# A change to a kernel

A Trainium2 kernel in Tile. Each change is traced through the code before it is run; then its result is given, and at the end why.

## The inputs

From the reference program:

~~~python
D_MODEL = 2048
BATCH = 1
SEQ = 256
DEPTH = 1
HEAD_DIM = 128
N_HEADS_SB = (D_MODEL // HEAD_DIM) // 2
N_HEADS_DSA = (D_MODEL // HEAD_DIM) - N_HEADS_SB
SB_WIDTH = N_HEADS_SB * HEAD_DIM
DSA_WIDTH = N_HEADS_DSA * HEAD_DIM
IDX_HEADS = 16
IDX_DIM = 64
TOPK_MAX = 256
ROPE_THETA = 500000.0
ROPE_FRACTION = 4
D_FF = 5504
CONV_WIDTH = 3
Q_BLOCK = 128
EPS = 1e-6
NEG_BIG = -1e30
COL_SIZES = (
    SB_WIDTH, SB_WIDTH, SB_WIDTH,
    DSA_WIDTH, HEAD_DIM, HEAD_DIM,
    IDX_HEADS * IDX_DIM, IDX_DIM,
    IDX_HEADS,
)
IN_COLS = sum(COL_SIZES)
SPLIT_POINTS = tuple(int(v) for v in np.cumsum(COL_SIZES)[:-1])
_first_inputs = first_inputs
_narrow_inputs = first_inputs
DEPTH_2 = 2
CHUNK = 64
A_HEADS = 6
A_DIM = A_HEADS * HEAD_DIM
B_HEADS = 6
B_Q_LORA = 512
B_KV_LORA = 256
B_NOPE = 128
B_ROPE = 64
B_V = 128
B_DIM = B_HEADS * B_V
ROPE_THETA_2 = 10000.0
C_HEADS = 4
C_QK = 64
C_V = 2 * C_QK
C_DIM = C_HEADS * C_V
REL_BUCKETS = 32
REL_MAX_DIST = 128
def setup_inputs(seed=0):
    out = dict(first_inputs(seed))
    for name, value in second_inputs(seed + 1).items():
        if name != "x":
            out[name + "_2"] = value
    return out
def setup_inputs(seed=0):
    import zlib
    import numpy as np
    out = dict(_drawn_inputs(seed))
    spreads = {}
    factors = {'norm_g_2': 8.0,
     'b_forget_2': 4.833,
     'mla_q_norm_g_2': 8.0,
     'w_uq_2': 4.701,
     'mla_kv_norm_g_2': 8.0,
     'w_ukv_2': 3.452,
     'lambda_q1_2': 8.0,
     'lambda_k1_2': 8.0,
     'lambda_q2_2': 64.0,
     'lambda_k2_2': 64.0,
     'diff_subln_g_2': 8.0,
     'rel_bias_2': 2.907,
     'final_norm_g_2': 8.795}
    for name, (base, spread) in spreads.items():
        noise = np.random.default_rng([zlib.crc32(name.encode()), seed]).standard_normal(out[name].shape)
        drawn = base * np.exp(spread * noise) if base else spread * noise
        out[name] = __import__('jax').numpy.asarray(drawn.astype(out[name].dtype))
    for name, factor in factors.items():
        out[name] = (out[name] * factor).astype(out[name].dtype)
    return out
~~~

## The kernel

This version passes the check below. Parts that the changes do not touch are left out, as marked.

~~~python
import math
from collections import deque
import numpy as np
import concourse.bass as bass
import concourse.tile as tile
from concourse import mybir
from concourse._compat import with_exitstack
F32 = mybir.dt.float32
F32R = mybir.dt.float32r
I32 = mybir.dt.int32
AF = mybir.ActivationFunctionType
ALU = mybir.AluOpType
AX = mybir.AxisListType
D = 2048
T = 256
P = 128
KD = D // P
D_FF = 5504
NFF = D_FF // P
FF_CHUNKS = ((0, 15), (15, 14), (29, 14))
TOPK = 64
NIN1 = 5456
EPS = 1e-6
NEG = -1e30
MARK = -3e38
BIG = 3e38
A_H, B_H, C_H = 6, 6, 4
IN_SIZES = (768, 768, 768, 6, 768, 512, 256, 64, 768, 512, 512, 512, 512)
IN_OFF = [0]
for _n in IN_SIZES:
    IN_OFF.append(IN_OFF[-1] + _n)
(O_AQ, O_AK, O_AV, O_AF, O_AG, O_CQ, O_CKV, O_KR, O_BG, O_DQ, O_DK, O_DV, O_DG, NIN2) = IN_OFF
COLUMNS = (
    ("c", 16), ("norm1_g", 16), ("b_ada", 96), ("sb_norm_g", 8), ("dsa_norm_g", 8), ("norm2_g", 16), ("final_norm_g", 16), ("norm_g_2", 32),
    ("mla_q_norm_g_2", 8), ("mla_kv_norm_g_2", 4), ("diff_subln_g_2", 2), ("final_norm_g_2", 16), ("conv_w0", 86), ("conv_w1", 86), ("conv_w2", 86), ("conv_b", 86),
)
TWO_PI = 2.0 * math.pi
LN_SET = "natural_log_exp_and_others"
CST = {}
LANES = 3
RAW, AHEAD, HIGH_AHEAD = 7, 4, 3
GAP = {"diff": 2, "sb": 1}
ADA_FIFO = 3
ADA_PARTS = (0, 1, 2, 4, 8, 12, 16)
ADA_ENGINES = "TTTPTTPPPTTTTT"
ADA_STEPS = ((0, 6, 8), (6, 17, 16), (17, 31, 16), (31, 46, 16), (46, 88, 60))
# ... lines 47 to 53 stand in the diff
H2_TILES = (0, 4, 5, 8)
LEAD_IN, LEAD_FF = 4, 9
T5_AT = 180
def _t5_bucket(rel):
    n = np.abs(rel)
    base = np.where(rel > 0, 16, 0)
    edges = (8, 12, 16, 23, 32, 46, 64, 91)
    large = 7 + sum((n >= e).astype(np.int64) for e in edges)
    return base + np.where(n < 8, n, large)
def _constants():
    cols = []
    def put(name, a):
        full = np.zeros((P, a.shape[1]), np.float32)
        full[: a.shape[0]] = a
        CST[name] = (sum(c.shape[1] for c in cols), a.shape[1])
        cols.append(full)
    i = np.arange(P)
    put("ident", np.eye(P, dtype=np.float32))
    put("ntri", np.where(i[:, None] >= i[None, :], -1.0, 0.0))
    put("st01", (i[:, None] < i[None, :]).astype(np.float32))
    put("stneg", np.where(i[:, None] < i[None, :], 0.0, NEG))
    put("causal", np.concatenate([np.zeros((P, P)), np.where(i[None, :] <= i[:, None], 0.0, NEG)], 1))
    put("chunk", np.concatenate([np.zeros((P, P)), np.where(i[None, :] // 64 <= i[:, None] // 64, 0.0, NEG)], 1))
    def swap(width, rot):
        m = np.zeros((P, P), np.float32)
        for b in range(0, P, width):
            for j in range(rot):
                m[b + (j + rot // 2) % rot, b + j] = 1.0
        return m
    dup = np.concatenate([np.eye(64), np.eye(64)], 1)
    pix, pb = swap(64, 16), swap(64, 64)
    put("perm1", np.concatenate([np.pad(dup, ((0, 64), (0, 0))), np.pad(np.concatenate([pix[:64, :64]] * 2, 1), ((0, 64), (0, 0)))], 1))
    put("perm2", np.concatenate([pb, np.pad(dup, ((0, 64), (0, 0))), np.pad(np.concatenate([pb[:64, :64]] * 2, 1), ((0, 64), (0, 0)))], 1))
    def freq(width, rot, theta):
        half = rot // 2
        f = (np.float64(theta) ** (-np.arange(half) / half)).astype(np.float32)
        col, sign = np.zeros((P, 1), np.float32), np.zeros((P, 1), np.float32)
        for b in range(0, P, width):
            col[b : b + half, 0] = f
            col[b + half : b + rot, 0] = f
            sign[b : b + half, 0] = -1.0
            sign[b + half : b + rot, 0] = 1.0
        return col, sign
    fds, sds = freq(128, 32, 500000.0)
    fix, six = freq(64, 16, 500000.0)
    put("freq", np.concatenate([fds, fix, sds, six], 1))
    fb, sb = freq(64, 64, 10000.0)
    ang = (np.arange(T, dtype=np.float32)[None, :] * fb).astype(np.float32).astype(np.float64)
    put("rope2", np.concatenate([np.cos(ang), np.sin(ang) * sb], 1))
    onehot = np.zeros((32, 384), np.float32)
    rel = np.arange(-255, 128)
    onehot[_t5_bucket(rel), np.arange(383)] = 1.0
    put("onehot", onehot)
    return np.ascontiguousarray(np.concatenate(cols, 1).astype(np.float32))
class Lane:
    def __init__(self, psum, pool, n):
        self.psum, self.pool, self.n = psum, pool, n
    def ps(self, which, shape):
        return self.psum.tile(shape, F32, tag=f"l{self.n}{which}", name=f"l{self.n}{which}")
    def sb(self, tag, shape, dt=F32):
        return self.pool.tile(shape, dt, tag=f"l{self.n}_{tag}", name=f"l{self.n}_{tag}")
class Side:
    def __init__(self, lanes):
        self.lanes = lanes
        self.run = [None] * len(lanes)
        self.wait = deque()
# ... lines 120 to 124 left out
        self.open = {}
    def spawn(self, group, fn, after=()):
        self.open[group] = self.open.get(group, 0) + 1
        if group == "ada":
            self.wait.appendleft((group, fn, after))
        else:
            self.wait.append((group, fn, after))
    def pick(self, n):
        for j, (group, fn, after) in enumerate(self.wait):
            if self.tick >= self.next.get(group, 0) and not any(self.open.get(a, 0) for a in after):
# ... lines 135 to 140 left out
    def resume(self, n):
# ... lines 142 to 145 left out
        except StopIteration:
            self.run[n] = None
            self.open[group] -= 1
# ... lines 149 to 169 left out
    def drain(self, *groups):
        while any(self.open.get(g, 0) for g in groups):
# ... lines 172 to 175 left out
        while any(r is not None for r in self.run) or self.wait:
            self.advance()
            self.late()
class Step:
# ... lines 180 to 195 left out
    def views(self, raw, split):
        at, k0, out = 0, 0, []
        whole = all(n == T for _, n, _ in self.parts)
        for kc, n in [(sum(k for k, _, _ in self.parts), T)] if whole else [(k, n) for k, n, _ in self.parts]:
            out.append((raw[:, at : at + kc * n].rearrange("p (k n) -> p k n", n=n), split[:, k0 : k0 + kc, :n]))
            at, k0 = at + kc * n, k0 + kc
        return out
@with_exitstack
def kernel_body(ctx, tc, I, out, plan):
    nc = tc.nc
    cst = I["constants"]
    PE, ACT, DVE = nc.tensor, nc.scalar, nc.vector
    cp = ctx.enter_context(tc.tile_pool(name="cp", bufs=1))
    sp = ctx.enter_context(tc.tile_pool(name="sp", bufs=1))
    wp = ctx.enter_context(tc.tile_pool(name="wp", bufs=1))
# ... lines 211 to 214 left out
    side = Side([Lane(pp, lp, n) for n in range(LANES)])
    XT = cp.tile([P, KD, T], F32, name="XT")
    def slot(tag, name):
        return sp.tile([P, 2, T], F32, tag=tag if isinstance(tag, str) else f"s{tag}", name=name)
    class Act:
# ... lines 220 to 226 left out
        def H(self, k):
            return self.both(k)[:, 0, :]
        def L(self, k):
            return self.both(k)[:, 1, :]
    def b2(t, n=2):
        return t.unsqueeze(1).broadcast_to([t.shape[0], n, t.shape[1]])
    def ring(name, shape=(P, 2, T)):
        return lp.tile(list(shape), F32, tag="w", bufs=3, name=name)
# ... lines 235 to 254 left out
    def split(dst, src, scale=None):
        h, l = dst
        ACT.activation(h, src, AF.Copy) if scale is None else ACT.activation(h, src, AF.Identity, scale=scale)
        if scale is None:
            DVE.tensor_tensor(l, src, h.bitcast(F32), ALU.subtract)
        else:
            DVE.scalar_tensor_tensor(l, src, scale, h.bitcast(F32), op0=ALU.mult, op1=ALU.subtract)
    def rsqrt(L, dst, ms, n, pre=None, w=T):
# ... lines 263 to 268 left out
        ACT.activation(r, ms, AF.Ln, scale=1.0 / n, bias=EPSC)
        DVE.tensor_scalar(e, ms, -0.5 / n, -0.5 * EPS, op0=ALU.mult, op1=ALU.add)
        ACT.activation(r, r, AF.Exp, scale=-0.5)
        DVE.tensor_tensor(e, e, r, ALU.mult)
        DVE.tensor_tensor(e, e, r, ALU.mult)
        DVE.scalar_tensor_tensor(dst, e, 1.5, r, op0=ALU.add, op1=ALU.mult)
# ... lines 275 to 280 left out
    for j in range(0, KD, 4):
        nc.sync.dma_start(XT[:, j : j + 4, :], I["x"][:, j : j + 4, :])
    posi = sp.tile([P, T], I32, tag="m3l", name="posi")
    nc.gpsimd.dma_start(posi, bass.AP(tensor=I["positions"].tensor, offset=I["positions"].offset, ap=[[0, P], [1, T]]))
    MOD = cp.tile([P, 96], F32, name="MOD")
# ... lines 286 to 306 left out
    BLOCKS = [(f"k{k0}", k0 * P, D + k0 * P, (k1 - k0) * P) for k0, k1 in zip(ADA_PARTS, ADA_PARTS[1:])]
    BLOCKS += [(f"b{b}", 1024 * b, 1024 * b + 512, 512) for b in (4, 5)]
    BLOCKS += [(f"n{k0}", 3 * D + k0 * P, 4 * D + k0 * P, 512) for k0 in range(0, KD, 4)]
# ... lines 310 to 317 left out
    def ada_view(t, o0, o1, n):
        w = o1 - o0
        lo = o0 - o0 % w
        return t[:, lo : lo + 2 * w].rearrange("p (h c) -> p h c", h=2)[:, :, o0 - lo : o0 - lo + n]
# ... lines 322 to 326 left out
    def ada_finish(L, blk, acc):
# ... lines 328 to 337 left out
        dst, bias = (ada_view(t, blk[1] // P, blk[2] // P, 2 * nj).rearrange("p h (a j) -> p h a j", j=nj) for t in (MOD, col("b_ada", 0, 96)))
        src = ps.rearrange("p j (h a r) -> p h a j r", h=2, a=2)[:, :, :, :, 0]
        for h in range(2):
            DVE.tensor_tensor(dst[:, h], src[:, h], bias[:, h], ALU.add)
        yield
        ada_done.add(blk[0])
    def ada_on_pe(L, blk):
        w = blk[3]
        acc = L.ps("a", [P, w // 2])
        for k0 in range(0, KD, 1024 // w):
            while not (len(ada_fifo) > 1 and ada_fifo[1][3] + 1 <= ada["tick"]):
                yield
            for k in range(k0, k0 + 1024 // w, 512 // w):
# ... lines 351 to 355 left out
    def ada_eat(most=9):
        while most and ada_fifo and ada_fifo[0][3] + 1 <= ada["tick"]:
            most -= 1
            (blk, engine), k, raw, _ = ada_fifo[0]
            if engine == "P":
                if ada["busy"] is None and k == 0:
                    ada["busy"] = blk
                    side.spawn("ada", lambda L: ada_on_pe(L, blk))
# ... lines 364 to 368 left out
            if k == (1, nj - 1, 1):
                dst, bias = (ada_view(t, blk[1] // P, blk[2] // P, nj) for t in (MOD, col("b_ada", 0, 96)))
                DVE.tensor_tensor(dst, SUMS[:, :, :nj, 0], bias, ALU.add)
# ... lines 372 to 376 left out
            return wp.tile([P, 1024], F32, tag="raw", bufs=RAW, name="ada")
        tag, n = ("wl", 3) if ada["taken"] < 4 else ("wh", HIGH_AHEAD + 1)
        return wp.tile([P, 1024], F32, tag=tag, bufs=n, name="ada")
# ... lines 380 to 402 left out
    def mod(part, m):
        return MOD[:, part * 16 + m : part * 16 + m + 1]
    steps = []
    def mm_feature(ps, act, ks, n, first, last):
        blocks = [(m, min(P, n - m * P)) for m in range((n + P - 1) // P)]
        def go(wh, wl):
            order = [(j, m) for m in range(len(blocks)) for j in range(len(ks))] if last else [(j, m) for j in range(len(ks)) for m in range(len(blocks))]
            for j, m in order:
# ... lines 411 to 413 left out
                    for x, (a, b) in enumerate(((wh, act.H(k)), (wh, act.L(k)), (wl, act.H(k)))):
                        PE.matmul(o, a[:, j, wsl], b, start=first and j == 0 and m == 0 and x == 0,
                                  stop=last and j == len(ks) - 1 and x == 2, skip_group_check=True)
        return go
    def mm_halves(ps, act, ks, first, last):
        def go(wh, wl):
            order = [(j, m) for m in range(2) for j in range(len(ks))] if last else [(j, m) for j in range(len(ks)) for m in range(2)]
            for j, m in order:
                msl = slice(m * P, (m + 1) * P)
                end = last and j == len(ks) - 1
                PE.matmul(ps[0][m], wh[:, j, msl], act.both(ks[j]), start=first and j == 0, stop=False, skip_group_check=True)
                PE.matmul(ps[0][m][:, 1, :], wl[:, j, msl], act.H(ks[j]), start=False, stop=end, skip_group_check=True)
        return go
    def mm_token(ps, act, ks, n, first, last):
        def go(wh, wl):
            for j, k in enumerate(ks):
                for tt in range(2):
                    tsl = slice(tt * P, (tt + 1) * P)
                    for x, (a, b) in enumerate(((act.H(k), wh), (act.L(k), wh), (act.H(k), wl))):
                        PE.matmul(ps[0][:, tt, :n], a[:, tsl], b[:, j, :n],
                                  start=first and j == 0 and tt == 0 and x == 0,
                                  stop=last and j == len(ks) - 1 and x == 2, skip_group_check=True)
        return go
    def unit(loads, n, ks, act, evac, token=False, pre=None, kc=4, koff=0, pre_at=0, delay=0, halves=None):
        ps = [None]
        pieces = [ks[i : i + kc] for i in range(0, len(ks), kc)]
        for i, pk in enumerate(pieces):
            first, last = i == 0, i == len(pieces) - 1
            parts = [(len(pk), n, [(o, w, name, row + (pk[0] - koff) * P, c) for o, w, name, row, c in loads])]
            if halves:
                core = mm_halves(ps, act, pk, first, last)
            elif token:
                core = mm_token(ps, act, pk, n, first, last)
            else:
                core = mm_feature(ps, act, pk, n, first, last)
# ... lines 449 to 454 left out
            steps.append(Step(parts, mm, (lambda: evac(ps[0])) if last else None, pre if i == pre_at else None, delay))
    def mat(name, c0, n, row=0):
        return [(0, n, name, row, c0)]
    G = {}
    HALF = (Act("m", 0, 4), Act("a", 0, 0))
    MIX, H2 = Act("m"), Act("a")
# ... lines 461 to 468 left out
    def start_x():
        ps = side.lanes[-1].ps("b", [P, T])
        ada["tick"] += 1
        for j in range(4):
            x = [XT[:, 4 * j + 2 * h : 4 * j + 2 * h + 2, :] for h in range(2)]
            sq, more = ring("sq"), slot(f"a{5 + j % 2}h", "more")
# ... lines 475 to 481 left out
    def keep_busy(L, which, n, rhs=None):
        ps = L.ps(which, [P, T])
        for _ in range(n):
            PE.matmul(ps, ones, XT[:, 0, :] if rhs is None else rhs, start=True, stop=True)
    def ms_ps(L, acc, which="b"):
# ... lines 487 to 491 left out
    def rope_tables():
# ... lines 493 to 498 left out
        DVE.tensor_scalar(g, g, magic, None, op0=ALU.subtract)
# ... lines 500 to 509 left out
        for j in range(2):
            ACT.activation(COS1[:, j, :], g[:, j, :], AF.Sin, bias=HALFPI, scale=-1.0)
# ... lines 512 to 516 left out
    def h_tile(act, k, RS, a, sh, pool=False):
        t = ring("ht", (P, T))
        if pool:
            nc.gpsimd.tensor_tensor(t, XT[:, k, :], RS, ALU.mult)
            nc.gpsimd.tensor_scalar(t, t, a[:, k : k + 1], None, op0=ALU.mult)
        else:
            DVE.scalar_tensor_tensor(t, XT[:, k, :], a[:, k : k + 1], RS, op0=ALU.mult, op1=ALU.mult)
        b = mod(sh, k)
        ACT.activation(act.H(k), t, AF.Identity, bias=b)
        DVE.scalar_tensor_tensor(act.L(k), t, b, act.H(k).bitcast(F32), op0=ALU.add, op1=ALU.subtract)
    def acol(dst, lo, n, part, gname):
        DVE.scalar_tensor_tensor(dst[:, lo : lo + n], MOD[:, part * 16 + lo : part * 16 + lo + n], 1.0, col(gname, lo, n), op0=ALU.add, op1=ALU.mult)
# ... lines 529 to 543 left out
    def first_tile(k):
        x = xn[:, k, :]
        v = ring("hv", (P, T))
        a, b = a1[:, k : k + 1], mod(0, k)
        ACT.activation(HALF[0].H(k), x, AF.Identity, bias=b, scale=a)
        DVE.tensor_scalar(v, x, a, b, op0=ALU.mult, op1=ALU.add)
        DVE.tensor_tensor(HALF[0].L(k), v, HALF[0].H(k).bitcast(F32), ALU.subtract)
# ... lines 551 to 556 left out
    def rope_tile(L, s, perm, R, cos, sin, nt=2):
# ... lines 558 to 566 left out
        DVE.tensor_tensor(t[:R, :nt], src, b2(sin[:R], nt), ALU.mult)
        DVE.tensor_tensor(s[:R, :nt], s[:R, :nt], b2(cos[:R], nt), ALU.mult)
# ... lines 569 to 600 left out
    def indexer(L, qt):
# ... lines 602 to 604 left out
        for g in range(4):
            ps = [L.ps("ab"[j], [P, 2, T]) for j in range(2)]
            for m in range(2):
                for j in range(2):
                    po = 64 * j
                    PE.matmul(ps[j][:, m, :n], S[f"qix{g}"][po : po + 64, m, tsl], kix[po : po + 64, :n], start=True, stop=True)
# ... lines 611 to 635 left out
    def softmax(L, z, Pt, masks, scale, tag=""):
        mx = L.sb("mx" + tag, [P, 2])
        sm = L.sb("sm" + tag, [P, 2])
        for qt, (a, b) in enumerate(QS):
            DVE.tensor_tensor_reduce(Pt[:, a:b], z[:, a:b], masks[qt], -scale, BIG, ALU.add, ALU.min, mx[:, qt : qt + 1])
        for qt, (a, b) in enumerate(QS):
            ACT.activation(Pt[:, a:b], Pt[:, a:b], AF.Exp, bias=mx[:, qt : qt + 1], scale=-1.0, accum_out=sm[:, qt : qt + 1])
# ... lines 643 to 663 left out
    def merge(L, o, idx, g, acc, first):
        mix_pair(idx // 2)
        ACT.activation(MIX.H(idx), o, AF.Identity, scale=g)
        DVE.scalar_tensor_tensor(MIX.L(idx), o, g, MIX.H(idx).bitcast(F32), op0=ALU.mult, op1=ALU.subtract)
# ... lines 668 to 684 left out
    def dsa_head(L, h):
        z = L.ps("a", [P, 384])
        s = S[f"qds{h // 2}"]
        scores(z, [(s[:, h % 2, :], S["kvds"][:, 0, :])])
        yield True
        Pt = L.sb("t3", [P, 384])
        sel = selm.rearrange("p a b -> p (a b)")
        rc = softmax(L, z, Pt, (sel[:, 0:P], sel[:, P:]), P**-0.5)
        for qt, (a, b) in enumerate(QS):
            DVE.tensor_scalar(Pt[:, a:b], Pt[:, a:b], rc[:, qt : qt + 1], None, op0=ALU.mult)
        yield
        yield
        o = yield from pv(L, Pt, lambda tt: vds[:, tt, :])
        if done["d"] == 0:
            free.extend([f"m{j}{x}" for j in range(4) for x in "hl"])
        merge(L, o, 8 + h, col("dsa_norm_g", h), sqd, done["d"] == 0)
        done["d"] += 1
        done[h] = 1
        if done.get(h ^ 1):
            free.append(f"s{1 + h // 2}")
    def sb_head(L, h):
        z = L.ps("a", [P, 384])
        q, k = S[f"qsb{h // 2}"][:, h % 2, :], S[f"ksb{h // 2}"][:, h % 2, :]
        v = S[f"vsb{h // 2}"]
        hs = slice((h % 2) * P, (h % 2 + 1) * P)
        PE.matmul(z[:, 0:T], k[:, 0:P], q, start=True, stop=False, skip_group_check=True)
        PE.matmul(z[:, T:384], k[:, P:T], q[:, P:T], start=False, stop=False, skip_group_check=True)
        for a in (0, T):
            PE.matmul(z[:, a : a + P], ident, STNEG, start=False, stop=False, skip_group_check=True)
        yield True
        e = L.sb("t1", [P, 384])
        s = L.sb("t3", [P, 384])
        ACT.activation(e, z, AF.Abs)
        ACT.activation(e, e, AF.Exp, scale=-1.0)
        ACT.activation(e, e, AF.Ln, bias=ONE)
        DVE.scalar_tensor_tensor(s, z, 0.0, e, op0=ALU.max, op1=ALU.add)
        yield
        yield
        PE.matmul(z[:, 0:T], NTRI, s[:, 0:T], start=False, stop=False, skip_group_check=True)
        PE.matmul(z[:, P:T], NONE_, s[:, T:384], start=False, stop=False, skip_group_check=True)
        PE.matmul(z[:, T:384], NTRI, s[:, T:384], start=False, stop=True, skip_group_check=True)
        yield True
        w = L.sb("t2", [P, 384])
        ACT.activation(w, z, AF.Exp)
        yield
        o = L.ps("b", [P, T])
        PE.matmul(o, v[:, 0, hs], w[:, 0:T], start=True, stop=False, skip_group_check=True)
        PE.matmul(o[:, P:T], v[:, 1, hs], w[:, T:384], start=False, stop=True, skip_group_check=True)
        yield True
        merge(L, o, h, col("sb_norm_g", h), sqs, done["s"] == 0)
        done["s"] += 1
        done[8 + h] = 1
        if done.get(8 + (h ^ 1)):
            free.extend([f"s{5 + h // 2}", f"a{h // 2}l", f"a{h // 2}h"])
    def in_evac(name, i, first, last, how, scale=None, then=None):
        R = 80 if name == "small" else P
        nt = 1 if name == "small" else 2
        def ev(ps):
            if first:
                S[name] = slot(i, name)
            s = S[name][:R, :nt]
            f = scale if last and scale is not None else 1.0
            if how == "add":
                DVE.tensor_tensor(s, ps[:R, :nt], s, ALU.add)
            else:
                ACT.activation(s, ps[:R, :nt], AF.Copy, scale=f)
            if last and then:
                then()
        return ev
    def rope_now(name, perm, R, cos, sin, nt=2):
        def go():
            s, t = S[name][:R, :nt], ring("rot")[:R, :nt]
            DVE.stream_shuffle(t, s, perm)
            DVE.tensor_tensor(t, t, b2(sin[:R], nt), ALU.mult)
            DVE.tensor_tensor(s, s, b2(cos[:R], nt), ALU.mult)
            DVE.tensor_tensor(s, s, t, ALU.add)
        return go
    def h_part(L, lo, n):
        acol(a1, lo, n, 1, "norm1_g")
        yield
        for k in range(lo, lo + n):
            h_tile(HALF[k // 8], k, RS1, a1, 0)
            yield
    def after_qix():
        for qt in (1, 0):
            side.spawn("idx", lambda L, qt=qt: indexer(L, qt), after=("rix",))
    def after_qds():
        for h in range(8):
            side.spawn("dsa", lambda L, h=h: dsa_head(L, h), after=("rds", "idx"))
        side.spawn("rsd", lambda L: rs_o(L, sqd, RSd), after=("dsa",))
    def kvds_job():
        rope_now("kvds", SDS, 32, COSD, SIND, nt=1)()
        side.spawn("rds", vds_tok)
    def both(*fs):
        def go():
            for f in fs:
                f()
        return go
    class Whole:
        both = staticmethod(lambda k: HALF[k // 8].both(k))
        H = staticmethod(lambda k: HALF[k // 8].H(k))
        L = staticmethod(lambda k: HALF[k // 8].L(k))
    units = []
    def u(*args, **kw):
        units.append((args, kw))
    u("small", 5376, 80, "m0l", then=lambda: side.spawn("rix", small1))
    for j in range(4):
        then = rope_now(f"qix{j}", SIX, 96, COSI, SINI)
        u(f"qix{j}", 4352 + 256 * j, 256, f"m{j}h", then=both(then, after_qix) if j == 3 else then)
    u("kvds", 4096, 256, 0, then=kvds_job)
    for j in range(4):
        then = rope_now(f"qds{j}", SDS, 32, COSD, SIND)
        u(f"qds{j}", 3072 + 256 * j, 256, 1 + j, then=both(then, after_qds) if j == 3 else then)
    for j in range(4):
        u(f"ksb{j}", 1024 + 256 * j, 256, f"a{j}l")
        u(f"qsb{j}", 256 * j, 256, 5 + j, scale=P**-0.5)
        def heads(j=j):
            for h in (2 * j, 2 * j + 1):
                side.spawn("sb", lambda L, h=h: sb_head(L, h), after=("rix", "rds", "idx"))
            if j == 3:
                side.spawn("rss", lambda L: rs_o(L, sqs, RSs), after=("sb",))
        u(f"vsb{j}", 2048 + 256 * j, 256, f"a{j}h", then=heads, token=True)
    hstart = {}
    BANK_ALL = [("mm", 2), ("mm", 2)] + [(f"l{n}{x}", 1) for n in range(LANES) for x in "ab"]
    open_at = []
    def in_unit(n, k0, k1, how, bank, held, kc=4):
        (name, c0, w, i), kw = units[n][0], dict(units[n][1])
        first, last = k0 == 0, k1 == KD
        nt = (w + P - 1) // P
        R = min(w, P)
        token = kw.pop("token", False)
        end = n not in held if k0 == 0 else True
        ps = held.get(n) or [None]
        ev = in_evac(name, i, first or n in held, last, how, **kw)
        out = []
        def prep():
            ps[0] = pp.tile([P, 2, T], F32, tag=bank[0], bufs=bank[1], name=bank[0])
            if how == "put":
                ACT.copy(ps[0][:R], S[name][:R] if nt == 2 else b2(S[name][:R, 0, :]))
        for k in range(k0, k1, kc):
            ks = list(range(k, min(k + kc, k1)))
            start, stop = k == k0 and (k0 == 0 or how == "add"), k + kc >= k1 and end
            core = (mm_token if token else mm_feature)(ps, Whole, ks, w, start, stop)
            extra = None
            if w < P and stop:
                def extra(wh, k=ks[0]):
                    PE.matmul(ps[0][:R, 1, :], wh[:, 0, :R], Whole.H(k), start=False, stop=True, skip_group_check=True)
            def mm(wh, wl, core=core, extra=extra):
                core(wh, wl)
                if extra:
                    extra(wh)
            st = Step([(len(ks), w, [(0, w, W_IN, ks[0] * P, c0)])], mm, (lambda: ev(ps[0])) if stop else None,
                      prep=prep if k == k0 and bank else None)
            out.append(st)
        return out
    held, turn, at = {}, 0, 0
    for lo, hi, k0, k1, how in IN_PASSES:
        fresh = k0 == at and k0 > 1
        at = max(at, k1)
        if fresh:
            hstart[len(steps) - LEAD_IN] = (f"k{k0}",), f"hk{k0}", lambda L, k0=k0, n=k1 - k0: h_part(L, k0, n)
        here, kw = [], k1 - k0
        for n in range(lo, hi):
            if k1 <= 2 and n < 8:
                if k0 == 0:
                    held[n] = [None]
                bank = BANK_ALL[n] if k0 == 0 else None
            elif k1 < 12 and lo < 17:
                bank = (BANK_ALL[:2] + BANK_ALL[4:6])[turn % 4]
                turn += 1
            else:
                bank = BANK_ALL[0]
            here.append(in_unit(n, k0, k1, how, bank, held, kc=min(4, kw)))
        if k0 == 1:
            held.clear()
        if kw < 4:
            g = 4 // kw
            here = [Step.join([x[0] for x in here[j : j + g]], kw) for j in range(0, len(here), g)]
        else:
            here = [st for x in here for st in x]
        if fresh:
            here[0].pre = lambda k0=k0: side.drain(f"hk{k0}")
        if k1 == 12 and lo == 0:
            open_at.append(len(steps) + len(here) + 2)
        steps.extend(here)
    n_in = len(steps)
    sq1 = acc
    a2 = cp.tile([P, KD], F32, name="a2")
    def add_sq(acc, src, u, scale=None):
        sq = ring("sq")
        if scale is None:
            ACT.activation(sq, src, AF.Square)
        else:
            for j in range(2):
                ACT.activation(sq[:, j], src[:, j], AF.Square, scale=scale[j])
        if u == 0:
            nc.gpsimd.tensor_copy(acc, sq)
        else:
            nc.gpsimd.tensor_tensor(acc, acc, sq, ALU.add)
    def wout_evac(u, RS, last):
        def ev(ps):
            t = ring("wo")
            x = XT[:, 2 * u : 2 * u + 2, :]
            late = last and u >= 6
            if late:
                sq = side.lanes[8 - u].sb("t1", [P, 2, T])
                G["lastsq"] = G.get("lastsq", []) + [sq]
            for j in range(2):
                DVE.scalar_tensor_tensor(t[:, j], ps[:, j, :], mod(2, 2 * u + j), RS, op0=ALU.mult, op1=ALU.mult)
                if late:
                    DVE.tensor_tensor(x[:, j], x[:, j], t[:, j], ALU.add)
                    ACT.activation(sq[:, j], x[:, j], AF.Square)
            if not late:
# ... lines 898 to 908 stand in the diff
        return [f"n{k}" for k in range(k0, k1, 4)]
    def norm2():
        flush()
        side.close(1)
        L = side.lanes[0]
        RS2 = G["RS2"] = cp.tile([P, T], F32, tag="RSa", name="RS2")
        ps = L.ps("b", [P, T])
        for x, q in enumerate([sq1[:, 0], sq1[:, 1]] + [sq[:, j] for sq in G["lastsq"] for j in range(2)]):
            PE.matmul(ps, ones, q, start=x == 0, stop=x == 5)
        keep_busy(L, "a", 5)
        rsqrt(L, RS2, ps, D)
        keep_busy(L, "a", 1, RS2)
        h2_tiles(*H2_TILES[:2])
    def h2_tiles(lo, hi):
        for k in range(lo, hi):
            t = ring("ht", (P, T))
            (nc.gpsimd if k % 2 else DVE).tensor_tensor(t, G["xa"][k // 2][:, k % 2], G["RS2"], ALU.mult)
            ACT.activation(H2.H(k), t, AF.Identity, bias=mod(3, k))
            DVE.scalar_tensor_tensor(H2.L(k), t, mod(3, k), H2.H(k).bitcast(F32), op0=ALU.add, op1=ALU.subtract)
    def wout_start(groups, half):
        if half:
            ada_until("b4", "b5")
        side.drain(*groups)
    def h2_rest(L, k0, k1):
        acol(a2, k0, k1 - k0, 4, "norm2_g")
        yield
        for k in range(k0, k1):
            h_tile(H2, k, G["RS2"], a2, 3, pool=k % 2 == 1)
            yield
    W_OUT = ("w_out", 0)
    for half, RS in ((1, RSd), (0, RSs)):
        ks = list(range(8 * half, 8 * half + 8))
        groups = ("dsa", "rsd") if half else ("sb", "rss")
        for u_ in range(8):
            unit(mat(W_OUT, 256 * u_, 256), 256, ks, MIX, wout_evac(u_, RS, half == 0),
                 pre=(lambda g=groups, h=half: wout_start(g, h)) if u_ == 0 else None)
    n_wout = len(steps)
    W_UP, W_DOWN = ("w_up", 0), ("w_down", 0)
    partial = {}
    BANKS = (("mm", "mm"), ("l1a", "l1b"))
    banks = iter(n % 2 for n in range(1000))
    def fold(dst, ps, more=False):
        for m in range(2):
            a = dst[:, m, :]
            if more:
                DVE.tensor_tensor(a, ps[m][:, 0, :], a, ALU.add)
            else:
                ACT.copy(a, ps[m][:, 0, :])
            DVE.tensor_tensor(a, ps[m][:, 1, :], a, ALU.add)
    def part_evac(pair):
        def ev(ps):
            if pair in partial:
                fold(partial[pair], ps, more=True)
            else:
                partial[pair] = slot(f"m{pair // 2 + 1}{'hl'[pair % 2]}" if pair < 14 else 8 + len([x for x in FF_TWICE if 14 <= x < pair]), "part")
                fold(partial[pair], ps)
        return ev
    def up_evac(act, pair, j):
        def ev(ps):
            def gen():
                nonlocal ps
                if pair in partial:
                    part_evac(pair)(ps)
                    ps = partial[pair]
                else:
                    halves, ps = ps, ring("fu")
                    fold(ps, halves)
                y = ring("fy")
                for m in range(2):
                    c = pair + NFF * m
                    ACT.activation(y[:, m], ps[:, m, :], AF.Identity, bias=col("conv_b", c), scale=col("conv_w2", c))
                for m in range(2):
                    c = pair + NFF * m
                    DVE.scalar_tensor_tensor(y[:, m, 1:], ps[:, m, : T - 1], col("conv_w1", c), y[:, m, 1:], op0=ALU.mult, op1=ALU.add)
                    DVE.scalar_tensor_tensor(y[:, m, 2:], ps[:, m, : T - 2], col("conv_w0", c), y[:, m, 2:], op0=ALU.mult, op1=ALU.add)
                yield
                g = y[:, 0]
                ACT.activation(g, g, AF.Silu)
                DVE.tensor_tensor(g, g, y[:, 1], ALU.mult)
                split((act.H(j), act.L(j)), g)
                yield
            g = gen()
            next(g)
            soon.append(lambda: next(g))
# ... lines 993 to 996 left out
    def down_evac(nxt, u, c):
        def ev(ps):
# ... lines 999 to 1003 left out
            if c == 2:
                for j in range(2):
                    m = 2 * u + j
                    DVE.scalar_tensor_tensor(XT[:, m, :], down[u][:, j, :], mod(5, m), XT[:, m, :], op0=ALU.mult, op1=ALU.add)
                ms = [2 * u, 2 * u + 1]
                for m in ms:
                    split((nxt.H(m), nxt.L(m)), XT[:, m, :], scale=fgn[:, m : m + 1])
                x = XT[:, 2 * u : 2 * u + 2, :]
                add_sq(sq1, x, u)
                add_sq(sq2, x, u, scale=[col("final_norm_g", m) for m in ms])
        return ev
    def up_unit(pair, k0, k1, evac, pre=None):
        unit([(0, P, W_UP, 0, pair * P), (P, P, W_UP, 0, D_FF + pair * P)], 256,
             list(range(k0, k1)), H2, evac, pre=pre, halves=BANKS[next(banks)])
    def ff_pass(k0, k1):
        if k0:
            hstart[len(steps) - LEAD_FF] = norm2_blocks(k0, k1), f"h2{k0}", lambda L: h2_rest(L, k0, k1)
        return (lambda: side.drain(f"h2{k0}")) if k0 else norm2
    for k0, k1 in zip(FF_PARTS, FF_PARTS[1:-1]):
        pre = ff_pass(k0, k1)
        for n, pair in enumerate(FF_TWICE):
            up_unit(pair, k0, k1, part_evac(pair), pre=None if n else pre)
            if k0 == 0 and n == 1:
# ... lines 1027 to 1029 left out
                for x in range(1, len(H2_TILES) - 1):
                    steps[n_wout + x].pre = lambda x=x: h2_tiles(*H2_TILES[x : x + 2])
    def opened():
        side.shut = ()
    XA = [Act("a"), Act("a")]
    for c, (f0, nf) in enumerate(FF_CHUNKS):
        GV = Act("m")
        for j in range(nf):
            pair = f0 + j
            up_unit(pair, FF_PARTS[-2] if pair in FF_TWICE else 0, KD, up_evac(GV, pair, j), pre=None if pair else ff_pass(*FF_PARTS[-2:]))
# ... lines 1040 to 1051 left out
    def block2_consts():
        rp = cp.tile([P, 2 * T], F32, tag="k2", name="rope2")
        nc.gpsimd.dma_start(rp, cst[:, CST["rope2"][0] : CST["rope2"][0] + 2 * T])
        G["cosb"], G["sinb"] = rp[:, :T], rp[:, T:]
        pm = cp.tile([P, 4 * P], F32, tag="k3", name="perm2")
        nc.gpsimd.dma_start(pm[:, : 3 * P], cst[:, CST["perm2"][0] : CST["perm2"][0] + 3 * P])
        G["pb"], G["dupi"], G["dupb"] = (pm[:, j * P : (j + 1) * P] for j in range(3))
        G["chunk"] = const("chunk", tag="selm")
# ... lines 1060 to 1065 left out
        G["bf"] = bf
# ... lines 1067 to 1070 left out
        G["oh"], G["rb"], G["lamin"] = oh, rb, lam
    def t5_job(L):
        block2_consts()
        yield
        lam = G["lamin"]
# ... lines 1076 to 1080 left out
        G["lamd"] = d
# ... lines 1082 to 1084 left out
        PE.matmul(ps[:4], G["rb"][:32, :], G["oh"][:32], start=True, stop=True)
# ... lines 1086 to 1100 left out
        DVE.tensor_tensor(t5, t5, b2(G["chunk"], 4), ALU.add)
        G["t5"] = t5
        yield
    def rs_cols(L, RS, dst, hold=0):
# ... lines 1105 to 1112 left out
    def first_rs(L):
# ... lines 1114 to 1123 left out
        RSX = G["rsx"] = cp.tile([P, T], F32, tag="RSa", name="RSX")
        rsqrt(L, r2, ps2, D, pre=q)
        DVE.tensor_tensor(RSX, r1, r2, ALU.mult)
        side.spawn("rsc", lambda L: rs_cols(L, RSX, rsx, 3), after=("rsx",))
        side.spawn("x2", lambda L: second_x(L, r1))
        yield
    def second_x(L, r1):
        for m in range(KD):
            DVE.scalar_tensor_tensor(XT[:, m, :], XT[:, m, :], col("final_norm_g", m), r1, op0=ALU.mult, op1=ALU.mult)
# ... lines 1133 to 1135 left out
        ACT.activation(e, G["lamd"], AF.Exp)
        nl = cp.tile([P, 2], F32, name="lamv")
        gl = cp.tile([P, 2], F32, name="gl")
        for l in range(2):
            li = 0.8 - 0.6 * math.exp(-0.3 * l)
            DVE.scalar_tensor_tensor(nl[:, l : l + 1], e[:, l, 0:1], li, e[:, l, 1:2], op0=ALU.add, op1=ALU.subtract)
            DVE.tensor_scalar(gl[:, l : l + 1], col("diff_subln_g_2", l), 1.0 - li, None, op0=ALU.mult)
        G["lam"], G["gl"] = nl, gl
        yield
    def layer_rs(L):
# ... lines 1146 to 1148 left out
        RSX = G["rsx"]
        rsqrt(L, RSX, ps, D)
        side.spawn("rsc", lambda L: rs_cols(L, RSX, rsx, 3), after=("rsx",))
        yield
    def layer(l):
# ... lines 1154 to 1158 left out
        last = l == 1
# ... lines 1160 to 1162 left out
        def fm_evac(name, i, RS, scale=None, then=None, nt=2, R=P, need=False):
            def ev(ps):
# ... lines 1165 to 1167 left out
                rs = RS() if callable(RS) else RS
                if scale is None:
                    DVE.tensor_tensor(s[:R, :nt], ps[:R, :nt], b2(rs[:R], nt), ALU.mult)
                else:
                    DVE.scalar_tensor_tensor(s[:R, :nt], ps[:R, :nt], scale, b2(rs[:R], nt), op0=ALU.mult, op1=ALU.mult)
# ... lines 1173 to 1175 left out
        def tm_evac(name, i, rcol, then=None):
            def ev(ps):
                side.drain("rsc")
                s = S2[name] = slot(i, name)
                for tt in range(2):
                    ACT.activation(s[:, tt], ps[:, tt, :], AF.Copy, scale=rcol[:, tt : tt + 1])
# ... lines 1182 to 1184 left out
        RSX = lambda: G["rsx"]
        def small2(s):
# ... lines 1187 to 1190 left out
            def kr(L):
                yield from rope_dup(L, S2["krd"], s[:, 0, :], G["dupi"], G["dupb"], G["cosb"], G["sinb"])
            def af(L):
# ... lines 1194 to 1197 left out
                DVE.tensor_scalar(x[r], s[r, 0, :], G["bf"][r, l : l + 1], None, op0=ALU.add)
                ACT.activation(e[r], x[r], AF.Abs)
                ACT.activation(e[r], e[r], AF.Exp, scale=-1.0)
                ACT.activation(e[r], e[r], AF.Ln, bias=ONE[r])
                DVE.scalar_tensor_tensor(e[r], x[r], 0.0, e[r], op0=ALU.min, op1=ALU.subtract)
# ... lines 1203 to 1212 left out
            side.spawn("sm2", kr)
            side.spawn("sm2", af)
# ... lines 1215 to 1217 left out
        def fox(L, h):
# ... lines 1219 to 1225 left out
            M = L.sb("t2", [P, 384])
# ... lines 1227 to 1236 left out
        def mla(L, h):
# ... lines 1238 to 1245 left out
            ch = G["chunk"]
# ... lines 1247 to 1252 left out
        def diff(L, h):
# ... lines 1254 to 1262 left out
            t5 = G["t5"][:, h, :]
# ... lines 1264 to 1268 left out
            DVE.tensor_scalar(r2, r2, G["lam"][:, l : l + 1], None, op0=ALU.mult)
            for qt, (a, b) in enumerate(QS):
                DVE.tensor_scalar(P2[:, a:b], P2[:, a:b], r2[:, qt : qt + 1], None, op0=ALU.mult)
                DVE.scalar_tensor_tensor(P1[:, a:b], P1[:, a:b], r1[:, qt : qt + 1], P2[:, a:b], op0=ALU.mult, op1=ALU.subtract)
# ... lines 1273 to 1276 left out
            ACT.activation(oq, o, AF.Copy)
# ... lines 1278 to 1283 left out
            rs = L.sb("t2", [P, 384])[:, :T]
            rsqrt(L, rs, ps, P)
            DVE.scalar_tensor_tensor(oq, oq, G["gl"][:, l : l + 1], rs, op0=ALU.mult, op1=ALU.mult)
        H, CQ, M = XA[l], Act("m", 0, 5), Act("m")
        R = {}
        unit([(0, 64, W, 0, O_KR), (64, 6, W, 0, O_AF)], 70, kd, H,
             fm_evac("sm", 11, RSX, then=small2, nt=1, R=70, need=True),
             pre=lambda: (opened(), side.spawn("rsx", first_rs if l == 0 else layer_rs)), pre_at=3, delay=3)
        for j in range(3):
            unit(mat(W, O_AQ + 256 * j, 256), 256, kd, H, fm_evac(f"aq{j}", j, RSX, scale=P**-0.5))
        for j in range(3):
            unit(mat(W, O_AK + 256 * j, 256), 256, kd, H, fm_evac(f"ak{j}", f"m{j}h", RSX))
        for j in range(3):
            def then_a(s, j=j):
                for h in (2 * j, 2 * j + 1):
                    side.spawn("fox", lambda L, h=h: fox(L, h), after=("sm2",))
            unit(mat(W, O_AV + 256 * j, 256), 256, kd, H, tm_evac(f"av{j}", f"m{j}l", rsx, then=then_a), token=True)
        for j in range(2):
            unit(mat(W, O_DQ + 256 * j, 256), 256, kd, H, fm_evac(f"dq{j}", 3 + j, RSX, scale=0.125))
        for j in range(2):
            unit(mat(W, O_DK + 256 * j, 256), 256, kd, H, fm_evac(f"dk{j}", f"m{3 + j}h", RSX))
        for j in range(2):
            def then_c(s, j=j):
                for h in (2 * j, 2 * j + 1):
                    side.spawn("diff", lambda L, h=h: diff(L, h), after=("x2",))
            unit(mat(W, O_DV + 256 * j, 256), 256, kd, H, tm_evac(f"dv{j}", f"m{3 + j}l", rsx, then=then_c), token=True)
        def lora(gname, u, nu):
            def then(s):
                def gen(L):
                    i0 = 2 * u + (2 if nu == 2 else 0)
                    for j in range(2):
                        split((CQ.H(i0 + j), CQ.L(i0 + j)), s[:, j, :], scale=col(gname, 2 * nu * l + 2 * u + j))
# ... lines 1316 to 1323 left out
                    if u == nu - 1:
                        ps = ms_ps(L, acc)
                        yield True
                        rsqrt(L, R["rs", nu], ps, 256 * nu)
                        yield
                        if nu == 1:
                            yield from rs_cols(L, R["rs", nu], rsk)
                side.spawn("lora", gen)
            return then
        def lora_start():
            side.drain("x2")
            side.open["kv"] = 1
            R["rs", 2] = cp.tile([P, T], F32, tag="RSb", name="RSQ")
            R["rs", 1] = cp.tile([P, T], F32, tag="RSc", name="RSK")
# ... lines 1338 to 1340 left out
        for j in range(2):
            unit(mat(W, O_CQ + 256 * j, 256), 256, kd, H,
                 fm_evac(f"cq{j}", lambda j=j: R["x0"][:, 2 * j : 2 * j + 2, :], RSX, then=lora("mla_q_norm_g_2", j, 2)),
                 pre=lora_start if j == 0 else None)
        unit(mat(W, O_CKV, 256), 256, kd, H, fm_evac("ckv", 10, RSX, then=lora("mla_kv_norm_g_2", 0, 1)))
        GATES = [(O_AG, "aq", 0, j) for j in range(3)] + [(O_BG, "qn", 6, j) for j in range(3)] + [(O_DG, "dq", 12, j) for j in range(2)]
        WHERE = (11, lambda: R["x1"][:, 0:2, :], lambda: R["x1"][:, 2:4, :], 10, 8, 9, 11, 10)
        def gate(i):
            off, oname, i0, j = GATES[i]
            def then(s):
                def gen(L):
# ... lines 1352 to 1355 left out
                    for m in range(2):
                        k = i0 + 2 * j + m
                        split((M.H(k), M.L(k)), sg[:, m, :])
                    yield
                side.spawn("gate", gen, after=("kv", "fox", "diff", "mla"))
# ... lines 1361 to 1368 left out
            unit(mat(W, off + 256 * j, 256), 256, kd, H, fm_evac(f"g{i}", WHERE[i], RSX, then=then), pre=pre)
# ... lines 1370 to 1373 left out
        def rs_of(nu):
            return lambda: R["rs", nu]
# ... lines 1376 to 1378 left out
        def rope_b(name, nt=2):
            return lambda s: side.spawn("rb", lambda L: rope_tile(L, S2[name], G["pb"], P, G["cosb"], G["sinb"], nt=nt))
# ... lines 1381 to 1386 left out
        for j in range(3):
            def then_b(s, j=j):
                for h in (2 * j, 2 * j + 1):
                    side.spawn("mla", lambda L, h=h: mla(L, h), after=("rb", "sm2"))
                if j == 2:
                    side.open["kv"] = 0
# ... lines 1393 to 1399 left out
        if not last:
            def wo_evac(u):
                def ev(ps):
                    x = XT[:, 2 * u : 2 * u + 2, :]
                    DVE.tensor_tensor(x, x, ps, ALU.add)
                    for m in (2 * u, 2 * u + 1):
                        split((XA[1].H(m), XA[1].L(m)), XT[:, m, :], scale=col("norm_g_2", 16 + m))
# ... lines 1407 to 1410 left out
        else:
            fin = {}
            def fin_evac(u):
                def ev(ps):
                    x = XT[:, 2 * u : 2 * u + 2, :]
# ... lines 1416 to 1418 left out
                    else:
                        sq = fin["sq"] = ring("sq")
# ... lines 1421 to 1423 left out
                    for j in range(2):
                        ACT.activation(x[:, j], x[:, j], AF.Copy, scale=col("final_norm_g_2", 2 * u + j))
# ... lines 1426 to 1429 left out
            def finish():
# ... lines 1431 to 1436 left out
                for u in range(8):
                    x = XT[:, 2 * u : 2 * u + 2, :]
                    DVE.tensor_tensor(x, x, b2(r), ALU.mult)
# ... lines 1440 to 1443 left out
    ada_before = [b[0] for b in BLOCKS if b[0][0] == "k"] + ["b4", "b5"] + norm2_blocks(*FF_PARTS[:2])
    def spread(lo, hi, count):
        for x in range(count):
            steps[lo + x * (hi - lo) // count].ada += 1
    at = 0
    for lo, hi, count in ADA_STEPS:
        spread(lo, hi, count)
        at += count
    spread(n_in, n_wout - 4, sum(KD * b[3] // 512 for b in BLOCKS if b[0] in ada_before) - at + ADA_EXTRA)
    for lo, hi, count in ADA_FFN_STEPS:
        spread(n_wout + lo, n_wout + hi, count)
    steps[n_wout + T5_AT].pre = lambda: side.spawn("t5", t5_job)
# ... lines 1456 to 1466 left out
    bufs = {}
# ... lines 1468 to 1474 left out
            w = wp.tile([P, 4 * T], F32, tag="raw", bufs=RAW, name="raw")
            fetch(w, st.parts)
            bufs[j] = w
    def high(j):
        if 0 <= j < N:
# ... lines 1480 to 1482 left out
            for a, h in st.views(w, wh):
                ACT.activation(h, a, AF.Copy)
            bufs[j] = (w, wh)
    def low(j):
        if 0 <= j < N:
# ... lines 1488 to 1490 left out
            for (a, h), (_, l) in zip(st.views(w, wh), st.views(w, wl)):
                DVE.tensor_tensor(l, a, h.bitcast(F32), ALU.subtract)
            bufs[j] = (wh, wl)
    side.shut = (1,)
# ... lines 1495 to 1511 left out
    DVE.tensor_tensor(xn[:, 0], XT[:, 0, :], RS1, ALU.mult)
    first_tile(0)
    low(0)
    DVE.tensor_tensor(xn[:, 1], XT[:, 1, :], RS1, ALU.mult)
# ... lines 1516 to 1522 left out
    for i in range(N):
# ... lines 1524 to 1526 left out
        if i in hstart:
            blocks, group, job = hstart[i]
            ada_until(*blocks)
            side.spawn(group, job)
# ... lines 1531 to 1571 left out
    for at, n, parts in plan:
# ... lines 1573 to 1599 left out
~~~

## The check

Each version is built for the chip and then run in the instruction-level simulator with its race detector on. The run must end, and the outputs must be finite and agree with the reference within bounds. A version can fail by a data race, a semaphore race, a deadlock, NaN or inf, wrong values, a read of memory that it has not written, or a refusal by the build. The simulator fills memory that was never written with NaN and refuses most reads of bytes that still belong to an earlier tile. Tile gives a tile its slot at its first write; tiles of one tag take their slots in the order in which the code first writes them, while other ready work may be reordered; a deadlock over slots is found when the kernel is built. The race detector takes semaphore waits and drains, with what follows from them, as order. Queue order serves between TensorE's matmuls and transposes, except in the row-tile case below; on another engine it does not order a compute instruction's write after an earlier compute instruction's read, whatever the distance. It also counts as data races, when nothing orders them, two engines on one PSUM bank and 32-partition quadrant, reads included; two matmuls from different row tiles of one tiling mode into one bank and quadrant; and two Pool instructions in which different Q7 cores both read or both write the same 16 partitions, the cores being counted from each operand's start partition. A wait on an engine's compute instruction covers its earlier compute instructions. Most reads of SBUF or PSUM bytes last written under another tensor's name are refused, padding included.

## Change 1, to the kernel above

~~~diff
--- before.py
+++ after.py
@@ -47,7 +47,7 @@
 ADA_EXTRA = 11
 ADA_FFN_STEPS = ((2, 26, 21), (80, 230, 32))
 IN_PASSES = ((0, 8, 0, 1, ""), (0, 8, 1, 2, ""), (8, 22, 0, 2, ""), (0, 22, 2, 4, "put"), (0, 17, 4, 8, "put"),
-             (0, 5, 8, 12, "put"), (17, 22, 4, 8, "put"), (5, 10, 8, 12, "put"), (0, 5, 12, 16, "put"), (5, 10, 12, 16, "put"), (10, 17, 8, 16, "put"), (17, 22, 8, 16, "put"))
+             (0, 5, 8, 12, "put"), (17, 22, 4, 8, "put"), (5, 10, 8, 12, "put"), (5, 10, 12, 16, "put"), (0, 5, 12, 16, "put"), (10, 17, 8, 16, "put"), (17, 22, 8, 16, "put"))
 IN_WIDE = 8
 FF_TWICE = (0, 1, 3, 4, 7, 9, 10, 12, 13, 16, 18, 22, 24)
 FF_PARTS = (0, 8, 16)
@@ -898,11 +898,12 @@
                 DVE.tensor_tensor(x, x, t, ALU.add)
                 if last:
                     add_sq(sq1, x, u)
-                if last and u == 5:
+                if last and u == 4:
                     ada_until(*norm2_blocks(*FF_PARTS[:2]))
                     acol(a2, 0, FF_PARTS[1], 4, "norm2_g")
                     G["xa"] = [slot(f"m{6 + j // 2}{'hl'[j % 2]}", "xa") for j in range(4)]
-                    for k in range(FF_PARTS[1]):
+                if last and 4 <= u < 6:
+                    for k in range(4 * u - 16, 4 * u - 12):
                         ACT.activation(G["xa"][k // 2][:, k % 2], XT[:, k, :], AF.Copy, scale=a2[:, k : k + 1])
         return ev
     def norm2_blocks(k0, k1):
~~~

### Trace

1. Hunk 1 swaps two entries of `IN_PASSES`: `(5, 10, 12, 16, "put")` now precedes `(0, 5, 12, 16, "put")`. It touches the order of steps, the `fresh`/`at` logic, bank tag "mm", and the order in which `then` callbacks spawn jobs. Hunk 2 moves `ada_until`, `acol` and the four `xa` slots (tags m6h, m6l, m7h, m7l) from u = 5 to u = 4, and divides the eight `Copy` activations between u = 4 and u = 5.

2. Does the swap break the preparation of the k = 12..15 tiles? `at` runs 1, 2, 2, 4, 8, 12, 12, 12. At the new eighth follower `(5,10,12,16)`, `k0 == at` holds (12 = 12), so `fresh` is true and `at` becomes 16. `hstart` gets group "hk12", and `here[0].pre` drains it before the pass. At `(0,5,12,16)`, 12 differs from 16, so nothing is spawned twice. The tiles are ready for both passes.

3. Banks and `open_at`: for both swapped passes k1 = 16, so `bank = BANK_ALL[0]`, the "mm" pair, as before. `open_at` depends on `k1 == 12 and lo == 0`, which only `(0,5,8,12)` meets. In these two passes each unit has kw = 4, hence one step; both passes still have five steps. The partial sum in `S[name]` comes from the 8..12 pass of the same unit, and both of these precede. Accumulation is sound.

4. Which callbacks move? Units by index are: 0 small, 1 to 4 qix0 to qix3, 5 kvds, 6 to 9 qds0 to qds3. In `in_evac`, `then` runs only when `last`, that is k1 == KD. Formerly unit 0 spawned "rix" and unit 4 ran `after_qix`, which spawned two "idx" jobs; kvds_job and `after_qds` came afterwards. Now unit 5 spawns "rds", unit 9 spawns eight "dsa" jobs, and only then do units 0 to 4 reach their last pass.

5. Do the "dsa" jobs still wait for the indexer? Their condition is `after=("rds", "idx")`. `pick` tests `not any(self.open.get(a, 0) for a in after)`. `open["idx"]` is raised only by `spawn`, so before `after_qix` it is absent and `get` returns 0. A group that was never spawned therefore looks finished. "rix" is not in the tuple, so spawning small1 in between does not hold them either.

6. Can a head run in that gap? From qds3's evacuation to qix3's there are five steps. "rds" was spawned at kvds, four steps before qds3. Once `vds_tok` ends, `open["rds"]` is 0 and the first "dsa" entries are eligible; "dsa" has no entry in `GAP`. The indexers cannot have started. How many turns a step grants and how long `vds_tok` takes are in left-out lines, but about ten steps lie between kvds and qix3.

7. What does a head read? After `scores` and one yield, `sel = selm.rearrange(...)` feeds `softmax`, whose `tensor_tensor_reduce` reads `masks[qt]`. The selection mask is the product of `indexer(L, qt)`, whose matmuls read `S["qix{g}"]`; its writes to `selm` are left out, though the "idx" dependency is there for it. No printed line writes `selm` earlier. Tile orders accesses as traced, so a read traced ahead of its writer gets no wait on it. The bytes are unwritten, or NaN in the simulator.

8. A second effect: a first head that gets through `pv` with `done["d"] == 0` puts m0h to m3l on `free`, although these tags hold small and qix, still needed by the last passes and the indexer. A reuse then would claim those bytes for another tile while the old one has readers to come; whether that is a refused read or a slot cycle is left open here. Users of `free` are left out.

9. Hunk 2: at u = 4 of half 0, XT pairs 0 and 1 are final, and k = 0..3 read exactly those; at u = 5, k = 4..7 read pairs 2 and 3. Half 0 takes `ks` 0..7, the m0 to m3 tiles, so m6 and m7 are past their w_out use in half 1. `acol` follows `ada_until` in the same block, and `h2_tiles` comes after both halves. Nothing wrong is visible; `ada_until`'s body is left out.

10. Hunk 2 holds. The swap defeats the "idx" dependency, and DSA heads are expected to read `selm` before the indexer has written it. An unwritten read is met first; a slot deadlock from step 8 is the next candidate, and wrong values would need an initial write to `selm` that no printed line shows.

Verdict before the run: it reads memory that it has not written, or goes out of bounds (chance of passing: 5 in 100).

### Result

The version deadlocked.

~~~text
DeadlockException: Deadlock detected!
Tile mix8_2937 (needed by I-2939, InstActivation from kernel.py::666) is waiting for a slot of tag 'm0h' of pool 'sp' (bufs=1); all of that tag's slots are held by qix0_365.
Tile raw_3060 (needed by I-3061, InstDMACopy from kernel.py::304) is waiting for a slot of tag 'raw' (without tag= or offset=, a tile's tag is its name) of pool 'wp' (bufs=7); all of that tag's slots are held by ada_2991, ada_2993, ada_3058, raw_2814, raw_2871, raw_2929, raw_2995.
If the tiles on a line above must be live at the same time, raise bufs= for their tag or give some of them another tag.
  line 1596, in kernel: with tile.TileContext(nc) as tc:
~~~

## Trying a fix

Step 8, through the gap in step 5, found it: mix8_2937, head 0's `MIX.H(8)` in `merge` (I-2939), wants m0h from qix0_365 before the indexer's reads. The raw line is likely a consequence. The heads must be spawned after "idx", in `after_qix`.

~~~diff
--- before.py
+++ after.py
@@ -769,4 +769,5 @@
         for qt in (1, 0):
             side.spawn("idx", lambda L, qt=qt: indexer(L, qt), after=("rix",))
+        after_qds()
     def after_qds():
         for h in range(8):
@@ -795,5 +796,5 @@
     for j in range(4):
         then = rope_now(f"qds{j}", SDS, 32, COSD, SIND)
-        u(f"qds{j}", 3072 + 256 * j, 256, 1 + j, then=both(then, after_qds) if j == 3 else then)
+        u(f"qds{j}", 3072 + 256 * j, 256, 1 + j, then=then)
     for j in range(4):
         u(f"ksb{j}", 1024 + 256 * j, 256, f"a{j}l")
~~~

With the swapped passes, qds3 is complete before qix3, so `after_qix` can queue both indexers and then the eight heads; `open["idx"]` is 2 when the heads are first examined. The "sb" heads are spawned later and stay behind them in the queue. The indexers and heads now start about five steps later than in the original, which shifts lane and slot timing in left-out code. The earlier `ada_until` in hunk 2 also remains untested. Chance of passing: 80 in 100.

The patched version passed the check.

The patched version passes, so the build's slot deadlock is gone; it was not run on a chip. The patch cures the fault and keeps the swap; the heads wait for no more than `after` already asked. It now relies on qds3 finishing before qix3, as `after_qix` spawns both groups. The "sb" heads' `after=("rix", "rds", "idx")` relies on pass order too. Hunk 2 passed with it, but no run tested it alone.

## Why change 1 failed

The rule is in `pick`: `not any(self.open.get(a, 0) for a in after)` holds back a job only for groups whose count in `open` is above zero. `spawn` raises that count, and for "kv" the code also sets it by hand with `side.open["kv"] = 1`; "idx" has no such hold. Before the change, units 0 to 4 had their last pass first, so both "idx" jobs were queued before any head; the order of `IN_PASSES` protected the slots, not the tuple alone. By the message, `qix0_365` holds the one slot of m0h that mix8 needs, and the indexers' reads of it come later in the code than mix8's first write. `mix_pair` and the other lines that would show how the cycle closes are left out.

On a chip. The build stops while the instructions are being ordered, so no program exists and nothing reaches a chip.

The trace in hindsight. Steps 4 to 6 found the cause, and step 8 named this mechanism. Step 10 then ranked it second: "An unwritten read is met first". A slot deadlock is found when the kernel is built, whereas an unwritten read like step 7's, traced ahead of its writer, is met only when the program runs in the simulator, so the deadlock comes first whenever both exist. Step 8 also left the choice between "a refused read or a slot cycle" open, and the build gave the cycle.

Step 7's unwritten read of `selm` was never reached, since the failing version did not get past the build. In the patched version the heads wait for the indexers, and the check met no such read. Step 9 is wrong on one point: it gives half 0 "the m0 to m3 tiles", yet the message puts the mix tile of index 8, which half 1 reads, on the first of those tags, so its reason for m6 and m7 being past their use does not stand. The moved `xa` code is unchanged in the patched version and passed as part of it.

To carry over. When a change reorders units whose completion callbacks spawn jobs, check that the jobs of each `after` group that the waiting job needs are spawned, or the group is held open by hand as "kv" is, before that job can be picked; a group with nothing open reads as finished here. Where a slot cycle and a run-time fault both follow, forecast the one the build finds.
